# A change to a kernel

A Trainium2 kernel in raw Bass. Each change is traced through the code before it is run; then its result is given, and at the end why.

## The inputs

From the reference program:

~~~python
D_MODEL = 1024
BATCH = 1
SEQ = 256
DEPTH = 2
D_FF = 2816
DN_HEADS = 4
DN_HEAD_DIM = 128
DN_KEY_DIM = DN_HEADS * DN_HEAD_DIM
DN_VAL_DIM = DN_HEADS * DN_HEAD_DIM
DN_CONV = 4
DN_CHUNK = 64
CV_CHANNELS = 512
CV_KERNEL = 31
MLA_HEADS = 4
MLA_Q_LORA = 384
MLA_KV_LORA = 256
MLA_NOPE = 128
MLA_ROPE = 64
MLA_V = 128
ATTN_BLOCK = 128
ROPE_THETA = 10000.0
N_BRANCHES = 3
DEEPNORM_ALPHA = (2 * DEPTH) ** 0.25
DEEPNORM_BETA = (8 * DEPTH) ** -0.25
NORM_EPS = 1e-5
IN_SIZES = (DN_KEY_DIM, DN_KEY_DIM, DN_VAL_DIM, DN_VAL_DIM, DN_HEADS, DN_HEADS,
            2 * CV_CHANNELS, MLA_Q_LORA, MLA_KV_LORA, MLA_ROPE, N_BRANCHES * D_MODEL)
D_IN = sum(IN_SIZES)
N_MIXERS = 2
CONV_WIDTH = 3
ATTN_GROUPS = ((128, 1), (512, 4), (2048, 16))
N_GROUPS = len(ATTN_GROUPS)
HEADS_PER_GROUP = 5
HEAD_DIM = 64
ATTN_WIDTH = N_GROUPS * HEADS_PER_GROUP * HEAD_DIM
N_EXPERTS = 8
TOP_K = 2
D_FF_EXPERT = 2816
RMS_EPS = 1e-6
N_EVEN = (DEPTH + 1) // 2
N_ODD = DEPTH // 2
def setup_inputs(seed=0):
    out = dict(first_inputs(seed))
    for name, value in second_inputs(seed + 1).items():
        if name != "x":
            out[name + "_2"] = value
    return out
def setup_inputs(seed=0):
    import zlib
    import numpy as np
    out = dict(_drawn_inputs(seed))
    spreads = {}
    factors = {'b_gate': 8.0,
     'dn_a_log': 2.888,
     'dn_norm_w': 18.223,
     'cv_glu_b': 7.794,
     'cv_dw_b': 6.033,
     'cv_ln_g': 8.0,
     'cv_ln_b': 8.0,
     'cv_b_pw2': 4.579,
     'mla_q_norm_w': 8.0,
     'mla_kv_norm_w': 8.0}
    for name, (base, spread) in spreads.items():
        noise = np.random.default_rng([zlib.crc32(name.encode()), seed]).standard_normal(out[name].shape)
        drawn = base * np.exp(spread * noise) if base else spread * noise
        out[name] = jnp.asarray(drawn.astype(out[name].dtype))
    for name, factor in factors.items():
        out[name] = (out[name] * factor).astype(out[name].dtype)
    return out
~~~

## The kernel

This version passes the check below. Parts that the changes do not touch are left out, as marked.

~~~python
from contextlib import ExitStack
import numpy as np
import concourse.bass as bass
from concourse import mybir
F32 = mybir.dt.float32
F32R = mybir.dt.float32r
I32 = mybir.dt.int32
ALU = mybir.AluOpType
ACT = mybir.ActivationFunctionType
AX = mybir.AxisListType
P = 128
SEQ, D, DEPTH = 256, 1024, 2
TT = SEQ // P
KD = D // P
FF, FSTEP = 2816, 256
NS = FF // FSTEP
FB = FSTEP // P
# ... lines 18 to 29 left out
PANEL = 512
KR_COLS, LAST_COLS = 192, 200
GATE_PANELS = 3 * D // PANEL
AH, AD, AG, AJ = 15, 64, 3, 5
AW = AH * AD
# ... lines 35 to 64 left out
SECOND_PANELS = (
# ... lines 66 to 77 left out
SECOND_COLUMNS, SECOND_ROWS = (1, 2, 3, 4, 5), (9, 10, 11, 12, 13)
# ... lines 79 to 86 left out
E_WIDTH, E_STEPS = 512, 6
# ... lines 88 to 90 left out
E_AT = (2 * DEPTH + 1) * NS
# ... lines 92 to 114 left out
def build(nc, a, out):
    with ExitStack() as ctx:
# ... lines 117 to 140 left out
        HT = sb("HT", [P, KD, SEQ])
        ffn_tmp = sb("ffn_tmp", [P, 2 * FB * SEQ])
# ... lines 143 to 167 left out
        small = sb("small", [P, 328])
# ... lines 169 to 177 left out
        banks = ctx.enter_context(nc.psum_tensor("banks", [P, 8, 512], F32))
# ... lines 179 to 183 left out
        gate_parts, up_parts, down_parts = parts(6144, 2048, KD, FSTEP), parts(10240, 2048, KD, FSTEP), parts(14336, 2048, FB, D)
        x_parts, unit_parts = parts(2048, 2048, KD, SEQ), parts(0, 512, FB, SEQ)
        last_down_parts, last_unit_parts = parts(6144, 2048, FB, D), parts(10240, 512, FB, SEQ)
        slot_x_parts, slot_unit_parts = parts(18432, 1024, KD, P), parts(20480, 512, E_WIDTH // P, P)
        def expert_shape(name):
            cols = expert_cols(int(name[1]))
# ... lines 190 to 198 left out
        def expert_parts(name):
            return [expert_high(name), expert_tile(name, True)]
# ... lines 201 to 306 left out
        gate_done, up_done, down_done = sem("gate_done"), sem("up_done"), sem("down_done")
        gate_high, up_high, down_high = sem("gate_high"), sem("up_high"), sem("down_high")
        gate_low, up_low, down_low = sem("gate_low"), sem("up_low"), sem("down_low")
        x_high, x_low = sem("x_high"), sem("x_low")
        unit_ready, unit_high = sem("unit_ready"), sem("unit_high")
        silu_done, act_ready, mod_used = sem("silu_done"), sem("act_ready"), sem("mod_used")
# ... lines 313 to 361 left out
        expert_used, expert_hi, expert_lo = gate_done, gate_high, gate_low
# ... lines 363 to 365 left out
        def expert_done(i, name, before=False):
            return i * E_LOADS + load_number(name) + 1 - (E_LOADS if before else 0)
        def expert_half(i, name, h, before=False):
            return E_BASE + expert_done(i, name, before) * 2 - 1 + h
# ... lines 370 to 380 left out
        def second_half(q):
            use, h = SECOND_SPLITS[q // 2], q % 2
            cols = SECOND_PANELS[use][1][0][4]
# ... lines 384 to 394 left out
        def _(sp):
# ... lines 396 to 399 left out
            def gate_load(gate, n, s):
                sp.wait_ge(gate_low, n + s + 1)
                sp.dma_start(gate_w[:], gate[:, :, columns(s % NS if isinstance(s, int) else s)]).then_inc(gate_in, 16)
            def up_load(up, n, s):
                sp.wait_ge(up_low, n + s + 1)
                sp.dma_start(up_w[:], up[:, :, columns(s % NS if isinstance(s, int) else s)]).then_inc(up_in, 16)
# ... lines 406 to 465 left out
            def panel_load(pieces, parity, l=None, use_name=None):
                at = 0
                for name, r0, nr, c0, cols in pieces:
                    k = -(-nr // P)
                    src = a[name][bass.ds(l, 1), r0:r0 + nr, c0:c0 + cols] if l is not None else a[name][0:1, r0:r0 + nr, c0:c0 + cols]
                    if nr % P:
                        dst = panel[parity][0:nr, at:at + cols]
                        src = src.rearrange("o p n -> p (o n)")
                    elif use_name == "rope_decay":
                        c = slice(0, KR_COLS) if cols == KR_COLS else slice(KR_COLS, LAST_COLS)
                        dst = v3(panel[parity], 0, k, LAST_COLS)[:, :, c]
                        src = src.rearrange("o (k p) n -> p (o k) n", p=P)
                    else:
                        dst = v3(panel[parity], at, k, cols)
                        src = src.rearrange("o (k p) n -> p (o k) n", p=P)
                    sp.dma_start(dst, src).then_inc(panel_in[parity], 16)
                    at += k * cols
            def split_load(pieces, use, l):
                name, r0, nr, c0, cols = pieces[0]
                src = a[name][bass.ds(l, 1), r0:r0 + nr, c0:c0 + cols].rearrange("o (k p) n -> p (o k) n", p=P)
                dst = v3(panel[use % 2], 0, KD, cols)
                for h, landed_half in enumerate((panel_in, panel_in_second)):
# ... lines 488 to 493 left out
            def second_split_load(pieces, use):
                name, r0, nr, c0, cols = pieces[0]
                src = a[name][0:1, r0:r0 + nr, c0:c0 + cols].rearrange("o (k p) n -> p (o k) n", p=P)
                dst = v3(panel[use % 2], 0, KD, cols)
                for h, landed_half in enumerate((panel_in, panel_in_second)):
                    if use in SECOND_COLUMNS and use >= 2:
                        sp.wait_ge(pair_done, DEPTH * 22 + 2 * (use - 2) + h + 1)
                    elif use in SECOND_ROWS and use - 2 in SECOND_ROWS and cols <= SECOND_PANELS[use - 2][1][0][4]:
# ... lines 502 to 506 left out
            def norm_loads(which, l):
                sp.dma_start(row_g[:], row(a[which + "_g"][bass.ds(l, 1), :])).then_inc(norm_in, 16)
                sp.dma_start(row_b[:], row(a[which + "_b"][bass.ds(l, 1), :])).then_inc(norm_in, 16)
# ... lines 510 to 535 left out
            for l in range(DEPTH):
# ... lines 537 to 543 left out
                for use, (use_name, pieces) in enumerate(MIXER_PANELS):
# ... lines 545 to 552 left out
                ffn_loads(of_layer("ffn2_w_gate", l), of_layer("ffn2_w_up", l), of_layer("ffn2_w_down", l), n + NS,
                          (mod[:, 1].rearrange("o (k p) n -> p (o k) n", p=P), l * 2 + 1), lambda: norm_loads("ln3", l))
            for use, (name, pieces) in enumerate(SECOND_PANELS):
# ... lines 556 to 563 left out
            first = [a[name][0, 0:1].rearrange("o (k p) n -> p (o k) n", p=P) for name in ("moe_w_gate_2", "moe_w_up_2")]
            c = slice(E_START[0], E_START[0] + E_WIDTH)
            second_panel_read(len(SECOND_PANELS))
            for h, landed_half in enumerate((expert_in, expert_in_second)):
                sp.dma_start(half_of(expert_tile("g0"), h), half_of(first[0], h)[:, :, c]).then_inc(landed_half[E_SLOT["g0"]], 16)
            sp.wait_ge(grow_done, 4)
            for h, landed_half in enumerate((expert_in, expert_in_second)):
                sp.dma_start(half_of(expert_tile("u0"), h), half_of(first[1], h)[:, :, c]).then_inc(landed_half[E_SLOT["u0"]], 16)
# ... lines 572 to 577 left out
            def expert_fetch(i, name, sources):
                s = int(name[1])
                source = sources["gud".index(name[0])]
                c = slice(E_START[s], E_START[s] + expert_cols(s))
                src = source[:, c.start // P:c.stop // P, :] if name[0] == "d" else source[:, :, c]
                for h, landed_half in enumerate((expert_in, expert_in_second)):
                    sp.wait_ge(expert_used, expert_half(i, E_AFTER[name], 1 if name in E_NARROW else h,
                                                        E_ORDER.index(E_AFTER[name]) >= E_ORDER.index(name)))
                    sp.dma_start(half_of(expert_tile(name), h), half_of(src, h)).then_inc(landed_half[E_SLOT[name]], 16)
            with sp.Fori(0, last_item) as i:
# ... lines 588 to 591 left out
                expert_fetch(i, "g0", following)
                expert_fetch(i, "d5", sources)
                expert_fetch(i, "u0", following)
# ... lines 595 to 604 left out
        def _(pool):
            def keep(tile, op, pattern, base, step, fill):
                pool.drain()
                nc.gpsimd.affine_select(out=tile, in_=tile, pattern=pattern, compare_op=op, fill=fill, base=base,
                                        channel_multiplier=step)
# ... lines 610 to 642 left out
            for l in range(DEPTH):
# ... lines 644 to 653 left out
                for first in (l * FFN_LAYER + NS, l * FFN_LAYER + FFN_LAYER)[:2 if l + 1 < DEPTH else 1]:
                    for i, half in enumerate((slice(0, KD // 2), slice(KD // 2, KD))):
                        pool.wait_ge(gate_high, first * 2 + i + 1)
                        last = nc.gpsimd.tensor_tensor(gate_parts[1][:, half, :], gate_w[:, half, :], gate_parts[0][:, half, :].bitcast(F32), ALU.subtract)
                    last.then_inc(gate_low, 1)
            pool.wait_ge(angle_ready, 1)
            nc.gpsimd.memset(band[:, 0, :, :], 0.0)
            keep(band[:, 0, 1, :], ALU.is_ge, [[1, P]], 0, -1, MASKED)
            for g in range(AG):
                for i in (0, 2):
# ... lines 664 to 669 stand in the diff
        def split_mm(out, w, x, start, stop):
            mm(out, w[0], x[0], start=start, stop=False)
            mm(out, w[0], x[1], start=False, stop=False)
            return mm(out, w[1], x[0], start=False, stop=stop)
        def ffn_in(bank, weights):
            for f in range(FB):
                for k in range(KD):
                    last = split_mm(banks[:, bank, f * SEQ:(f + 1) * SEQ], [w[:, k, f * P:(f + 1) * P] for w in weights],
                                    [v[:, k, :] for v in x_parts], k == 0, k == KD - 1)
            return last
        def ffn_gate(pe, n, s, ffn_in=ffn_in):
            pe.wait_ge(gate_low, n + s + 2)
            pe.wait_ge(silu_done, n + s + 1)
            ffn_in(4, gate_parts).then_inc(gate_done, 1)
# ... lines 684 to 692 left out
        def ffn_down_last(pe, n):
            for t in range(TT):
                for s, units, weights in ((NS - 2, unit_parts, down_parts), (NS - 1, last_unit_parts, last_down_parts)):
# ... lines 696 to 698 left out
                    for f in range(FB):
                        last = down_block(units, weights, f, t, False, s == NS - 1 and f == FB - 1)
                    if t == TT - 1:
                        last.then_inc(down_done, 1)
                    elif s == NS - 1:
                        last.then_inc(tile_done, 1)
        def ffn_down(pe, n, s, first=False, final=False, units=unit_parts, weights=down_parts, width=SEQ):
            pe.wait_ge(down_low, n + s + 2)
            pe.wait_ge(act_ready, n + s + 1)
            for f in range(FB):
# ... lines 709 to 717 stand in the diff
            ffn_down(pe, n, 0, first=True)
            with pe.Fori(2, NS - 1) as s:
                ffn_gate(pe, n, s)
                ffn_up(pe, n, s)
                ffn_down(pe, n, s - 1)
            ffn_gate(pe, n, NS - 1)
            ffn_up(pe, n, NS - 1)
            ffn_down_last(pe, n)
        def gather_pe(pe, i, in_halves=False):
            pe.wait_ge(pick_ready, i + 1)
            for b in range(KD):
                for t in range(TT):
                    last = mm(banks[:, 6 + b // 4, (b % 4) * P:(b % 4 + 1) * P], x_norm[:, t, b * P:(b + 1) * P], pick[:, t, :],
                              start=t == 0, stop=t == TT - 1)
# ... lines 732 to 750 stand in the diff
        def expert_turn_pe(pe, s, step):
            pe.wait_ge(unit_ready, step + 2)
            for f in range(expert_cols(s) // P):
                last = turn(banks[:, 3, f * P:(f + 1) * P], ffn_tmp[:, E_WIDTH + f * P:E_WIDTH + (f + 1) * P])
            last.then_inc(turned, 1)
        def expert_down_pe(pe, i, s, step, skipped=0):
            pe.wait_ge(act_ready, step + 1)
            w = expert_parts(f"d{s}")
# ... lines 759 to 762 left out
            if s == E_STEPS - 1:
                pe.wait_ge(expert_lo, expert_half(i, f"d{s}", 1))
# ... lines 765 to 769 left out
                last.then_inc(expert_used, 2 + skipped)
            else:
                for h in range(2):
                    pe.wait_ge(expert_lo, expert_half(i, f"d{s}", h))
# ... lines 774 to 776 left out
                    last.then_inc(expert_used, 1)
        def expert_pe(pe, i, final=False):
            at = E_AT + i * E_STEPS
            expert_gate_pe(pe, i, 1, at + 2)
# ... lines 781 to 788 left out
            for s in range(2, E_STEPS):
                expert_gate_pe(pe, i, s, at + s + 1)
                expert_turn_pe(pe, s - 1, at + s - 1)
                expert_up_pe(pe, i, s, at + s + 1)
                if s == E_STEPS - 2 and not final:
# ... lines 794 to 796 left out
            if not final:
                pe.wait_ge(x_low, (i + 1 + FFNS) * 2 + 2)
                expert_gate_pe(pe, i, 0, at + E_STEPS + 1)
            expert_down_pe(pe, i, E_STEPS - 1, at + E_STEPS - 1, 2 if final else 0)
            if not final:
# ... lines 802 to 804 left out
            if not final:
                pe.wait_ge(x_ready, SECOND_END[1] + i + 2)
            for t in range(TT):
                for c in range(2):
                    bank = banks[:, (2, 6)[t] + c, :]
                    mm(bank, weighT[:, t, :], slot_out[:, c * 512:(c + 1) * 512], start=True, stop=False)
                    last = mm(bank.rearrange("p (a b) -> p a b", a=4), weighT[:, t, :], slot_rest(c), start=False, stop=True)
                last.then_inc(scattered, 1)
        def spin(bank, n):
            for _ in range(n):
                mm(banks[:, bank, :], ident[:], level[:, 0:4, :].rearrange("p i c -> p (i c)"), start=True, stop=True)
        def mod_pe(pe, m, columns, blocks=range(24)):
            pe.wait_ge(mod_summed, m + 1)
            for i, b in enumerate(blocks):
# ... lines 819 to 839 left out
        act_fn = nc.scalar.activation
        def panel_high(act, n, s, landed_, done, tile, weights, high):
            act.wait_ge(landed_, (n + s) * 16 + 16)
            act.wait_ge(done, n + s + 1)
            for half in halves(tile):
                act_fn(weights[0][:, half, :], tile[:, half, :], ACT.Copy).then_inc(high, 1)
        def halves(tile):
            k = tile.shape[1] // 2
            return slice(0, k), slice(k, 2 * k)
        def gate_act(act, n, s):
            panel_high(act, n, s, gate_in, gate_done, gate_w, gate_parts, gate_high)
# ... lines 851 to 854 left out
        def turned_tile(t):
            bank = (6, 4)[t]
            return banks[:, bank:bank + 2, :].rearrange("p h (j c) -> p (h j) c", j=4)
        def turned_act(act, before):
            act.wait_ge(turned, before + 2)
            act_fn(x_parts[0][:, :, 0:P], turned_tile(0), ACT.Copy).then_inc(x_high, 1)
            for half, done in ((slice(0, 4), x_half), (slice(4, 8), x_high)):
                act.wait_ge(turned, before + 2 + half.stop // 4)
                act_fn(x_parts[0][:, half, P:], turned_tile(1)[:, half, :], ACT.Copy).then_inc(done, 1)
# ... lines 864 to 876 stand in the diff
                    gate_act(act, n, s + 1)
                    up_act(act, n, s + 1)
                    down_act(act, n, s)
# ... lines 880 to 888 stand in the diff
            tile, high = expert_tile(name), expert_high(name)
            at = E_ORDER.index(name) - 3
            whole = E_ORDER[at] in E_NARROW and name not in E_NARROW
            for h in which:
                half = halves(tile)[h]
                landed_half, base = ((expert_in, E_IN), (expert_in_second, [0] + [DEPTH] * 5))[h]
                act.wait_ge(landed_half[E_SLOT[name]], base[E_SLOT[name]] + (i * loads + own + extra) * 16 + 16)
                act.wait_ge(expert_used, expert_half(i, E_ORDER[at], 1 if whole else h, at < 0))
                act_fn(high[:, half, :], tile[:, half, :], ACT.Copy).then_inc(expert_hi, 1 if h else 1 + skipped)
        def expert_silu_act(act, i, s, step, width):
            act.wait_ge(expert_used, expert_half(i, f"g{s}", 1))
            act.wait_ge(unit_ready, step + 1)
            act_fn(ffn_tmp[:, 0:width], banks[:, 4, 0:width], ACT.Silu).then_inc(silu_done, 1)
        def expert_unit_act(act, s, step):
            blocks = expert_cols(s) // P
            act.wait_ge(turned, E_TURNED + step + 1 - E_AT)
            act_fn(slot_unit_parts[0][:, 0:blocks, :], banks[:, 3, 0:blocks * P].rearrange("p (f c) -> p f c", f=blocks),
                   ACT.Copy).then_inc(unit_high, 1)
        def expert_act(act, i, weigh_act, gathered_act, slots_act, last=False):
            at = E_AT + i * E_STEPS
# ... lines 909 to 919 left out
            final = E_STEPS - 1
            expert_silu_act(act, i, final, at + final, expert_cols(final))
            expert_unit_act(act, final - 1, at + final - 1)
            if not last:
                expert_high_act(act, i, "g0", which=(0,))
                act.wait_ge(expert_used, expert_half(i, f"u{final}", 1))
                x_high_act(act, slot_x_parts, P)
                expert_high_act(act, i, "g0", which=(1,))
            expert_high_act(act, i, f"d{final}", 2 if last else 0)
            expert_unit_act(act, final, at + final)
            if not last:
                expert_high_act(act, i, "u0")
                expert_silu_act(act, i, 0, at + E_STEPS, E_WIDTH)
            slots_act(i)
            if not last:
                expert_high_act(act, i + 1, "g1")
# ... lines 936 to 942 left out
        def ht_act(act, before, t):
            for half in range(2):
                act.wait_ge(turned, before + 2 * t + half + 1)
                act_fn(HT[:, 4 * half:4 * half + 4, t * P:(t + 1) * P],
                       banks[:, (6, 0)[t] + half, :].rearrange("p (b c) -> p b c", b=4), ACT.Copy).then_inc(ht_ready, 1)
        tt, ts, stt = nc.vector.tensor_tensor, nc.vector.tensor_scalar, nc.vector.scalar_tensor_tensor
# ... lines 949 to 952 left out
        def mod_vec(dve, m, j, cols):
            dve.wait_ge(mod_in, (m * MOD_UNITS + j) * 16 + 16)
            ts(mod_sum[:, cols], mod_w[:, 0, :], misc_col[:, 0:1], None, ALU.mult)
            for k in range(1, KD):
                dve.drain()
                stt(mod_sum[:, cols], mod_w[:, k, :], misc_col[:, k:k + 1], mod_sum[:, cols], ALU.mult, ALU.add)
            dve.drain().then_inc(mod_used, 1)
        def panel_low(dve, n, s, high, tile, weights, low):
            for i, half in enumerate(halves(tile)):
                dve.wait_ge(high, (n + s) * 2 + i + 1)
                last = tt(weights[1][:, half, :], tile[:, half, :], weights[0][:, half, :].bitcast(F32), ALU.subtract)
            last.then_inc(low, 1)
        def gate_vec(dve, n, s):
            panel_low(dve, n, s, gate_high, gate_w, gate_parts, gate_low)
        def up_vec(dve, n, s):
# ... lines 968 to 977 stand in the diff
            dve.wait_ge(x_half, f + 1)
            tt(x_parts[1][:, 0:4, P:], turned_tile(1)[:, 0:4, :], x_parts[0][:, 0:4, P:].bitcast(F32), ALU.subtract)
            dve.wait_ge(x_high, f * 2 + 2)
            tt(x_parts[1][:, 4:8, P:], turned_tile(1)[:, 4:8, :], x_parts[0][:, 4:8, P:].bitcast(F32), ALU.subtract).then_inc(x_low, 1)
        def unit_vec(dve, n, s, width):
            dve.wait_ge(silu_done, n + s + 2)
            dve.wait_ge(up_done, n + s + 2)
            tt(v3(ffn_tmp, FB * SEQ, width), ffn_tmp[:, 0:width], banks[:, 5, 0:width], ALU.mult).then_inc(unit_ready, 1)
        def ffn_vec(dve, n, m=None):
            def step(s, final=False):
                if not final:
                    gate_vec(dve, n, s + 1)
                if m is not None and not final:
                    mod_vec(dve, m, s + 1, bass.ds(s * MOD_COLS + MOD_COLS, MOD_COLS))
                elif m is not None:
                    mod_vec(dve, m, NS, slice(NS * MOD_COLS, 3 * D))
                    dve.drain().then_inc(mod_summed, 1)
                dve.drain()
                if final:
                    panel_low(dve, n, s, down_high, down_w, last_down_parts, down_low)
                unit_vec(dve, n, s, FB * SEQ)
                if not final:
                    up_vec(dve, n, s + 1)
                    down_vec(dve, n, s)
                units = last_unit_parts if final else unit_parts
                dve.wait_ge(unit_high, n + s + 1)
                tt(units[1], act_t, units[0].bitcast(F32), ALU.subtract).then_inc(act_ready, 1)
            up_vec(dve, n, 0)
            if m is not None:
                mod_vec(dve, m, 0, slice(0, MOD_COLS))
            gate_vec(dve, n, 1)
            unit_vec(dve, n, 0, FB * SEQ)
            up_vec(dve, n, 1)
            if m is not None:
                mod_vec(dve, m, 1, slice(MOD_COLS, 2 * MOD_COLS))
            down_vec(dve, n, 0)
            dve.wait_ge(unit_high, n + 1)
            tt(unit_parts[1], act_t, unit_parts[0].bitcast(F32), ALU.subtract).then_inc(act_ready, 1)
            with dve.Fori(1, NS - 1) as s:
                step(s)
            step(NS - 1, True)
        def expert_low_vec(dve, i, name, skipped=0, which=(0, 1)):
            tile, rest, high = expert_tile(name), expert_tile(name, True), expert_high(name)
            for h in which:
                half = halves(tile)[h]
                dve.wait_ge(expert_hi, (E_AT + expert_done(i, name)) * 2 - 1 + h)
                tt(rest[:, half, :], tile[:, half, :], high[:, half, :].bitcast(F32), ALU.subtract).then_inc(expert_lo, 1 if h else 1 + skipped)
        def expert_unit_vec(dve, i, s, step, width):
            dve.wait_ge(silu_done, step + 2)
            dve.wait_ge(expert_used, expert_half(i, f"u{s}", 1))
            tt(ffn_tmp[:, E_WIDTH:E_WIDTH + width], ffn_tmp[:, 0:width], banks[:, 5, 0:width], ALU.mult).then_inc(unit_ready, 1)
        def expert_rest_vec(dve, s, step):
            blocks = expert_cols(s) // P
            dve.wait_ge(unit_high, step + 1)
            tt(slot_unit_parts[1][:, 0:blocks, :], banks[:, 3, 0:blocks * P].rearrange("p (f c) -> p f c", f=blocks),
               slot_unit_parts[0][:, 0:blocks, :].bitcast(F32), ALU.subtract).then_inc(act_ready, 1)
        def expert_vec(dve, i, last=False):
            at = E_AT + i * E_STEPS
            expert_low_vec(dve, i, "u1")
            for s in range(1, E_STEPS - 1):
                expert_rest_vec(dve, s - 1, at + s - 1)
                if s == 1:
                    expert_low_vec(dve, i, "d0")
                expert_low_vec(dve, i, f"g{s + 1}")
                expert_unit_vec(dve, i, s, at + s, expert_cols(s))
                expert_low_vec(dve, i, f"u{s + 1}")
                expert_low_vec(dve, i, f"d{s}")
            final = E_STEPS - 1
            expert_rest_vec(dve, final - 1, at + final - 1)
            if not last:
                expert_low_vec(dve, i, "g0", which=(0,))
            expert_unit_vec(dve, i, final, at + final, expert_cols(final))
            if not last:
                x_low_vec(dve, i + FFNS + 1, slot_x_parts, P)
                expert_low_vec(dve, i, "g0", which=(1,))
            expert_low_vec(dve, i, f"d{final}", 2 if last else 0)
            expert_rest_vec(dve, final, at + final)
            if last:
                slots_vec(dve, i)
            else:
                expert_low_vec(dve, i, "u0")
                slots_vec(dve, i)
                expert_low_vec(dve, i + 1, "g1")
                expert_unit_vec(dve, i, 0, at + E_STEPS, E_WIDTH)
        def slots_vec(dve, i):
            for c in range(2):
                dve.wait_ge(slots_taken, USED_END + i * 2 + c + 1)
                last = tt(slot_rest(c), banks[:, c, :].rearrange("p (a b) -> p a b", a=4),
                          slot_out[:, c * 512:(c + 1) * 512].bitcast(F32).rearrange("p (a b) -> p a b", a=4), ALU.subtract)
            last.then_inc(slots_split, 1)
        def layer_norm(dve, m, scale, whole):
            for t in range(TT):
# ... lines 1070 to 1081 left out
                stt(H[:, t, :], H[:, t, :], moments[:, t, 0:1], row_g[:], ALU.subtract, ALU.mult)
# ... lines 1083 to 1090 left out
        def mixer_pe(pe, l):
# ... lines 1092 to 1101 left out
            def projection_half(use, first_pair, j):
                weights = half_ready(2 * SPLIT_USES.index(use) + j)
                bank = pair_bank(first_pair + j)
                for half in range(2):
                    for k in range(KD):
                        last = split_mm(bank[:, half * SEQ:(half + 1) * SEQ], [w[:, k, half * P:(half + 1) * P] for w in weights],
                                        [v[:, k, :] for v in x_parts], k == 0, k == KD - 1)
# ... lines 1109 to 1112 left out
            def turn_tile(t, bank):
                pe.wait_ge(norm_done, l * 6 + 2 + t + 1)
                for half in range(2):
                    for j in range(4):
                        b = 4 * half + j
                        last = turn(banks[:, bank + half, j * P:(j + 1) * P], H[:, t, b * P:(b + 1) * P])
                    last.then_inc(turned, 1)
            def project_tile(tile, j, t):
                for half in range(2):
                    c = (2 * j + half) * P
                    for k in range(KD):
                        last = mm(banks[:, 4 + j, half * SEQ + t * P:half * SEQ + (t + 1) * P], tile[:, k, c:c + P],
                                  HT[:, k, t * P:(t + 1) * P], start=k == 0, stop=k == KD - 1)
# ... lines 1126 to 1145 left out
            def row_halves(use, bank):
                for h in range(2):
                    weights = half_ready(2 * SPLIT_USES.index(use) + h)
                    for t in range(TT):
                        for j in range(4):
                            k = 4 * h + j
                            last = split_mm(banks[:, bank + t, :], [v[:, k, t * P:(t + 1) * P] for v in x_parts],
# ... lines 1153 to 1158 left out
            for t in range(TT):
                for k in range(KD):
                    last = mm(small_bank[:, LAST_COLS * t:LAST_COLS * (t + 1)], HT[:, k, t * P:(t + 1) * P], tile[:, k, :],
# ... lines 1162 to 1168 left out
            for which in range(2):
                for t in range(TT):
                    for h in range(HEADS):
                        last = turn(banks[:, 2 * which + t, h * HD:(h + 1) * HD], conv[:, 4 * which + h, t * P:(t + 1) * P])
# ... lines 1173 to 1266 left out
            def out_pair(bank, tile, src, kb, j):
                out_half(bank, tile, src, kb, j, 0)
                out_half(bank, tile, src, kb, j, 1).then_inc(y_done, 1)
# ... lines 1270 to 1302 left out
            for b in range(QB + KVB):
                bank = (0, 0, 1, 2, 2)[b]
# ... lines 1305 to 1401 left out
        def mixer_act(act, l):
# ... lines 1403 to 1406 left out
            def high(q):
# ... lines 1408 to 1427 left out
            copy(x_parts[0], HT[:]).then_inc(half_high, 1)
# ... lines 1429 to 1547 left out
            for b in range(QB + KVB):
                bank, at = (0, 0, 1, 2, 2)[b], (0, SEQ, 0, 0, SEQ)[b]
# ... lines 1550 to 1583 left out
        def mixer_vec(dve, l):
# ... lines 1585 to 1588 left out
            def low(first, last):
                for q in range(first, last):
                    raw_, rest, high = mix_half(q)
                    dve.wait_ge(half_high, l * MIX_SPLITS + q + 2)
                    tt(rest, raw_, high.bitcast(F32), ALU.subtract).then_inc(half_low, 1)
            dve.wait_ge(half_high, l * MIX_SPLITS + 1)
            tt(x_parts[1], HT[:], x_parts[0].bitcast(F32), ALU.subtract).then_inc(mix_low, 1)
# ... lines 1596 to 1724 left out
            tt(inv8, one(ident[:]).to_broadcast([P, TT * HEADS, P]), inv8, ALU.subtract).then_inc(inv_start, 1)
# ... lines 1726 to 1740 left out
            for i in range(5):
                for t in range(TT):
# ... lines 1743 to 1747 left out
                    tt(f, f, banks[:, t, :], ALU.subtract).then_inc(step_done, 1)
# ... lines 1749 to 1781 left out
            for c in range(4):
                t, r = c // 2, slice((c % 2) * CHUNK, (c % 2 + 1) * CHUNK)
                if c:
                    dve.wait_ge(read_done, l * 3 + c)
                    tt(v_new[r, t, :, :].rearrange("p h c -> p (h c)"), u_tok[r, t, :, :].rearrange("p h c -> p (h c)"),
                       banks[r, 0, :], ALU.subtract).then_inc(v_new_ready, 1)
# ... lines 1788 to 1823 left out
            for t in range(TT):
                q = banks[:, 3, t * SEQ:(t + 1) * SEQ].rearrange("p (h c) -> p h c", h=HEADS)
                k = lora[:, t, QL + KVL:704].rearrange("p (o c) -> p o c", o=1)
                for heads, src, dsts in ((HEADS, q, (q_rot[:, t, :, :],)), (1, k, (k_rot[:, t, 0:1, :], k_rot[:, t, 1:2, :]))):
# ... lines 1828 to 1837 left out
                    for dst in dsts:
                        tt(dst[:, :, 0:HALF], part_[0], part_[1], ALU.subtract)
# ... lines 1840 to 1867 left out
        FFNS = 2 * DEPTH + 1
        PAIRS, TAKEN = DEPTH * 22, DEPTH * 23
        @block.tensor
        def _(pe):
            for s in (gate_done, up_done, down_done):
# ... lines 1873 to 1879 left out
            for l in range(DEPTH):
# ... lines 1881 to 1887 left out
                ffn_pe(pe, n + NS, l * 2 + 1)
# ... lines 1889 to 1915 left out
            for j in range(2):
                for half in range(2):
                    c = (2 * j + half) * P
                    for k in range(KD):
                        last = mm(banks[:, 4 + j, half * SEQ:(half + 1) * SEQ], tile[:, k, c:c + P], HT[:, k, :],
# ... lines 1921 to 1946 left out
            ffn_pe(pe, FFN2, FFNS - 1)
            norm_pe(2)
            tile = v3(panel_ready(8), 0, KD, PANEL)
            for t in range(TT):
                for k in range(KD):
                    last = mm(banks[:, 4 + t, 0:PANEL], HT[:, k, t * P:(t + 1) * P], tile[:, k, :], start=k == 0, stop=k == KD - 1)
                last.then_inc(pair_done, 1)
            pe.wait_ge(mix_low, DEPTH + 2)
            for use in SECOND_ROWS:
                i = 2 * (use - 8)
                cols = SECOND_PANELS[use][1][0][4]
                if i >= 4:
                    pe.wait_ge(pair_taken, TAKEN + 8 + i - 2)
                for h in range(2):
                    weights = second_half_ready(2 * SECOND_SPLITS.index(use) + h)
                    for t in range(TT):
                        for j in range(4):
                            k = 4 * h + j
                            last = split_mm(banks[:, 4 + (i + t) % 4, 0:cols], [v[:, k, t * P:(t + 1) * P] for v in second_x_parts],
# ... lines 1966 to 1981 left out
            for h in range(AH):
# ... lines 1983 to 1987 left out
                r, b = slice((h % 2) * AD, (h % 2 + 1) * AD), h // 2
# ... lines 1989 to 2028 left out
            for t in range(TT):
                for k in range(KD):
                    last = mm(banks[:, 6, t * NE:(t + 1) * NE], HT[:, k, t * P:(t + 1) * P], router[:, k, :], start=k == 0, stop=k == KD - 1)
# ... lines 2032 to 2034 left out
            for t in range(TT):
                mm(banks[:, 7, t * NE:(t + 1) * NE], prefix[:], chosen[:, t, :], start=True, stop=t == 0)
                if t:
                    mm(banks[:, 7, t * NE:(t + 1) * NE], ones[:], chosen[:, 0, :], start=False, stop=True)
            for t in range(TT):
                mm(banks[:, 7, 16:16 + NE], ones[:], chosen[:, t, :], start=t == 0, stop=t == TT - 1)
            mm(banks[:, 6, 0:P], ones[:], prefix[:], start=True, stop=True).then_inc(counted, 1)
            spin(5, 10)
# ... lines 2043 to 2049 stand in the diff
            expert_pe(pe, last_item, True)
        @block.scalar
        def _(act):
            act.drain().then_inc(silu_done, 1)
            act.wait_ge(setup_turned, 1)
            act_fn(mod_bias[:], banks[:, 3, 0:P], ACT.Copy)
            act_fn(misc_col[:, 0:8], banks[:, 3, P:P + 8], ACT.Silu)
            act_fn(misc_col[:, 8:32], banks[:, 3, P + 8:P + 32], ACT.Copy)
            act_fn(small[:, 320:324], banks[:, 3, 160:164], ACT.Copy).then_inc(col_ready, 1)
            for l in range(DEPTH):
# ... lines 2060 to 2073 left out
                gate_act(act, n + NS, 0)
                std_act(act, l * LN_LAYER + 2, LN_EPS, [1])
                turned_act(act, l * 12 + 8)
                ffn_act(act, n + NS)
                std_act(act, l * LN_LAYER + 3, 4 * LN_EPS, [0])
                if l + 1 < DEPTH:
                    act.wait_ge(down_done, n + 2 * NS + 1)
# ... lines 2081 to 2096 left out
            def norm_act(j):
                for q in (0, 2):
                    act.wait_ge(turned, 4 * (NORMS + j) + q + 1)
                    for half in range(2):
                        b = 2 * q + half
                        last = act_fn(HT[:, b, :], banks[:, 4 + q, half * SEQ:(half + 1) * SEQ], ACT.Identity,
# ... lines 2103 to 2105 left out
            def norm_high_act(j):
                for q in range(4):
# ... lines 2108 to 2110 left out
                    for half in range(2):
                        b = 2 * q + half
                        last = act_fn(x_parts[0][:, b, :], banks[:, 4 + q, half * SEQ:(half + 1) * SEQ], ACT.Identity,
                                      scale=mod_scale[:, b:b + 1], bias=mod_col[:, 24 * j + b:24 * j + b + 1])
                    if q % 2:
                        last.then_inc(x_high, 1)
# ... lines 2117 to 2120 left out
            def second_high(q):
# ... lines 2122 to 2126 left out
                first = 2 * len(SECOND_COLUMNS)
                if q >= first + 3:
                    rows_free(act, SECOND_SPLITS[(q - 3) // 2], (q - 3) % 2)
                elif 3 <= q < first:
# ... lines 2131 to 2133 left out
            def second_x_high(j):
                act.wait_ge(ht_ready, 4 * (DEPTH + 1 + j))
                act_fn(second_x_parts[0], HT[:], ACT.Copy).then_inc(half_high, 1)
# ... lines 2137 to 2156 left out
            for i in range(12):
# ... lines 2158 to 2167 left out
                cols = min(PANEL, 2 * AW - PANEL * use) if i < 8 else AW // 2
                dst = a_qk[:, t, use * PANEL:use * PANEL + cols] if i < 8 else a_v[:, t, (use - 4) * cols:(use - 3) * cols]
                act_fn(dst, banks[:, 4 + i % 4, 0:cols], ACT.Copy).then_inc(pair_taken, 1)
            def blocks_act(dst, bank, q):
                if q < 3:
                    return act_fn(dst[:, 2 * q:2 * q + 2, :], banks[:, bank, :].rearrange("p (a b) -> p a b", a=2), ACT.Copy)
                act_fn(dst[:, 6, :], banks[:, bank, 0:SEQ], ACT.Copy)
                return act_fn(dst[0:AW % P, 7, :], banks[0:AW % P, bank, SEQ:], ACT.Copy)
# ... lines 2176 to 2193 left out
            def gathered_blocks(blocks):
                for b in blocks:
                    last = act_fn(HT[:, b, 0:P], banks[:, 6 + b // 4, (b % 4) * P:(b % 4 + 1) * P], ACT.Identity,
# ... lines 2197 to 2202 left out
            def slots_act(i):
                act.wait_ge(down_done, i + FFNS * NS + 2)
                act_fn(slot_out[:, 0:512], banks[:, 0, :], ACT.Copy).then_inc(slots_taken, 1)
                act.wait_ge(expert_used, expert_half(i, "d5", 1))
# ... lines 2207 to 2210 left out
            expert_high_act(act, -1, "g0")
            expert_high_act(act, -1, "u0", 2)
            act.wait_ge(plan_ready, 1)
            last_item = act.value_load(plan[0:1, ITEMS:ITEMS + 1], min_val=3, max_val=ITEMS - 2)
            for h, half in enumerate(halves(HT)):
# ... lines 2216 to 2220 left out
                act_fn(slot_x_parts[0][:, half, :], HT[:, half, 0:P], ACT.Copy).then_inc(x_high, 1)
            expert_high_act(act, 0, "g1")
            expert_silu_act(act, -1, 0, E_AT, E_WIDTH)
            with act.Fori(0, last_item) as i:
# ... lines 2225 to 2228 left out
        def _(dve):
            for s in (gate_low, up_low, down_low, unit_ready, mod_used):
# ... lines 2231 to 2245 left out
            for l in range(DEPTH):
# ... lines 2247 to 2253 left out
                layer_norm(dve, l * LN_LAYER + 1, 2 * ALPHA, (down_done, n + NS + 1))
# ... lines 2255 to 2257 left out
                ffn_vec(dve, n + NS, l * 2 + 1)
# ... lines 2259 to 2287 left out
            def second_low(first, last):
                for q in range(first, last):
                    raw_, rest, high = second_half(q)
                    dve.wait_ge(half_high, DEPTH * MIX_SPLITS + q + (2 if q < 2 * len(SECOND_COLUMNS) else 3))
                    tt(rest, raw_, high.bitcast(F32), ALU.subtract).then_inc(half_low, 1)
            def second_x_low(j):
                dve.wait_ge(half_high, DEPTH * MIX_SPLITS + (1 if j == 0 else 2 + 2 * len(SECOND_COLUMNS)))
                tt(second_x_parts[1], HT[:], second_x_parts[0].bitcast(F32), ALU.subtract).then_inc(mix_low, 1)
            second_x_low(0)
            second_low(0, 3)
            for g in (1, 2):
# ... lines 2299 to 2302 left out
                ts(hot, hot, 1.0, -MASKED, ALU.subtract, ALU.mult)
# ... lines 2304 to 2310 left out
            for i in range(4):
                two = slice(2 * i, 2 * i + 2)
# ... lines 2313 to 2325 left out
            for i in range(4):
                two = slice(2 * i, 2 * i + 2)
# ... lines 2328 to 2338 left out
            dve.wait_ge(x_high, (FFNS - 1) * 2 + 1)
            norm_vec(1, (0, 1))
            dve.drain()
            x_low_vec(dve, FFNS - 1)
# ... lines 2343 to 2347 left out
            dve.wait_ge(down_done, FFN2 + NS + 1)
# ... lines 2349 to 2354 left out
            for t in range(TT):
# ... lines 2356 to 2369 left out
                tt(dst[:, :, 0:HALF], p0, p1, ALU.subtract)
                tt(dst[:, :, HALF:], p2, p3, ALU.add).then_inc(a_rotated, 1)
            dve.wait_ge(setup_done, 1)
            def blocks_vec(dst, bank, q):
                if q < 3:
                    return nc.vector.tensor_copy(dst[:, 2 * q:2 * q + 2, :], banks[:, bank, :].rearrange("p (a b) -> p a b", a=2))
                nc.vector.tensor_copy(dst[:, 6, :], banks[:, bank, 0:SEQ])
                return nc.vector.tensor_copy(dst[0:AW % P, 7, :], banks[0:AW % P, bank, SEQ:])
# ... lines 2378 to 2389 left out
            for t in range(TT):
                own = a_neg[:, t * AH:(t + 1) * AH]
                low = a_low[:, t * AJ:(t + 1) * AJ]
                nc.vector.tensor_reduce(low, own.rearrange("p (g j) -> p j g", g=AG), AX.X, ALU.min)
                dve.drain()
                tt(a_up[:, t * AH:(t + 1) * AH].rearrange("p (g j) -> p g j", g=AG), low.rearrange("p (o j) -> p o j", o=1).to_broadcast([P, AG, AJ]),
                   own.rearrange("p (g j) -> p g j", g=AG), ALU.subtract)
# ... lines 2397 to 2412 left out
            for t in range(TT):
                for i, heads in enumerate((8, AH - 8)):
                    c = slice(8 * i * AD, (8 * i + heads) * AD)
# ... lines 2416 to 2451 left out
            tt(r_exp, r_second, r_first, ALU.subtract).then_inc(route_exp, 1)
# ... lines 2453 to 2465 left out
            for step, src, dst in ((1, passes, more), (2, more, end_item), (4, end_item, more)):
                dve.drain()
                nc.vector.tensor_copy(dst[:, 0:step], src[:, 0:step])
                tt(dst[:, step:], src[:, step:], src[:, 0:NE - step], ALU.add)
# ... lines 2470 to 2472 left out
            tt(first_item, end_item, passes, ALU.subtract)
# ... lines 2474 to 2477 left out
            def pick_expert(out_, src):
                tt(item_tmp, item_hot, by_expert(src), ALU.mult)
                dve.drain()
                nc.vector.tensor_reduce(out_, item_tmp, AX.X, ALU.add)
# ... lines 2482 to 2494 left out
            tt(item_pass, count_up[:, 0:ITEMS], item_pass, ALU.subtract)
# ... lines 2496 to 2501 left out
                for t in range(TT):
                    last = ts(weigh[:, t, :], count_up, mod_sum[:, bass.ds(256 + t * ITEMS + i, 1)], None, ALU.is_equal)
                last.then_inc(weigh_ready, 1)
            def pick_vec(i):
                for t in range(TT):
                    last = ts(pick[:, t, :], count_up, mod_sum[:, bass.ds(256 + t * ITEMS + i, 1)], None, ALU.is_equal)
                last.then_inc(pick_ready, 1)
            dve.drain().then_inc(sum_done, 2)
# ... lines 2510 to 2515 stand in the diff
            nc.vector.reciprocal(r_w1, r_w1)
            dve.drain()
            tt(r_exp, r_exp, r_w1, ALU.mult)
            tt(r_hot1, r_hot1, wide(r_w1, TT, NE), ALU.mult)
            dve.drain()
            tt(r_hot2, r_hot2, wide(r_exp, TT, NE), ALU.mult)
# ... lines 2522 to 2536 stand in the diff
                    b = (2, 6)[t]
                    stt(experts_sum[:, t, :], banks[:, b:b + 2, :].rearrange("p b c -> p (b c)"), mod_sum[:, bass.ds(288 + t * ITEMS + i, 1)],
                        experts_sum[:, t, :], ALU.mult, ALU.add).then_inc(sum_done, 1)
            with dve.Fori(0, last_item) as i:
                expert_vec(dve, i)
                sum_vec(i)
                weigh_vec(i + 1)
                pick_vec(i + 2)
# ... lines 2545 to 2578 left out
~~~

## The check

Each version is built for the chip and then run in the instruction-level simulator with its race detector on. The run must end, and the outputs must be finite and agree with the reference within bounds. A version can fail by a data race, a semaphore race, a deadlock, NaN or inf, wrong values, a read of memory that it has not written, or a refusal by the build. The simulator fills memory that was never written with NaN and refuses most reads of bytes that still belong to an earlier tile. The race detector takes semaphore waits and drains, with what follows from them, as order. Queue order serves between TensorE's matmuls and transposes, except in the row-tile case below; on another engine it does not order a compute instruction's write after an earlier compute instruction's read, whatever the distance. It also counts as data races, when nothing orders them, two engines on one PSUM bank and 32-partition quadrant, reads included; two matmuls from different row tiles of one tiling mode into one bank and quadrant; and two Pool instructions in which different Q7 cores both read or both write the same 16 partitions, the cores being counted from each operand's start partition. A wait on an engine's compute instruction covers its earlier compute instructions. Most reads of SBUF or PSUM bytes last written under another tensor's name are refused, padding included.

## Change 1, to the kernel above

~~~diff
--- before.py
+++ after.py
@@ -664,6 +664,7 @@
                     keep(band[:, g, i, :], ALU.is_ge, [[-1, P]], 0, 1, MASKED)
             pool.drain().then_inc(setup_done, 1)
         mm = nc.tensor.matmul
+        FIRST_BANK = 1
         def turn(out, tile):
             k = tile.shape[0]
             return nc.tensor.transpose(out, tile, ident[0:k, 0:k])
@@ -709,9 +710,23 @@
                 for t in range(width // P):
                     last = down_block(units, weights, f, t, first and f == 0, final and f == FB - 1)
             last.then_inc(down_done, 1)
+        def ffn_gate_first(pe, n, x_done):
+            pe.wait_ge(gate_low, n + 2)
+            pe.wait_ge(silu_done, n + 1)
+            pe.wait_ge(x_high, x_done)
+            high, low = gate_parts
+            for f in range(FB):
+                out_, cols = banks[:, FIRST_BANK, f * SEQ:(f + 1) * SEQ], slice(f * P, (f + 1) * P)
+                for k in range(KD):
+                    mm(out_, high[:, k, cols], x_parts[0][:, k, :], start=k == 0, stop=False)
+                    mm(out_, low[:, k, cols], x_parts[0][:, k, :], start=False, stop=False)
+                if f == 0:
+                    pe.wait_ge(x_low, x_done)
+                for k in range(KD):
+                    last = mm(out_, high[:, k, cols], x_parts[1][:, k, :], start=False, stop=k == KD - 1)
+            last.then_inc(gate_done, 1)
         def ffn_pe(pe, n, f):
-            pe.wait_ge(x_low, f * 2 + 2)
-            ffn_gate(pe, n, 0)
+            ffn_gate_first(pe, n, f * 2 + 2)
             ffn_up(pe, n, 0)
             ffn_gate(pe, n, 1)
             ffn_up(pe, n, 1)
@@ -732,19 +747,30 @@
                 if in_halves and b == KD // 2 - 1:
                     last.then_inc(gathered, 1)
             last.then_inc(gathered, 1)
-        def expert_in_pe(pe, i, name, bank, skipped=0, first=False):
+        def expert_gate_first(pe):
+            high, low = expert_parts("g0")
+            for h in range(2):
+                pe.wait_ge(expert_lo, expert_half(-1, "g0", h))
+                pe.wait_ge(x_high, FFNS * 2 + h + 1)
+                for k in range(KD // 2 * h, KD // 2 * (h + 1)):
+                    mm(banks[:, 4, :], slot_x_parts[0][:, k, :], high[:, k, :], start=k == 0, stop=False)
+                    mm(banks[:, 4, :], slot_x_parts[0][:, k, :], low[:, k, :], start=False, stop=False)
+            for h in range(2):
+                pe.wait_ge(x_low, FFNS * 2 + h + 1)
+                for k in range(KD // 2 * h, KD // 2 * (h + 1)):
+                    last = mm(banks[:, 4, :], slot_x_parts[1][:, k, :], high[:, k, :], start=False, stop=k == KD - 1)
+                last.then_inc(expert_used, 1)
+        def expert_in_pe(pe, i, name, bank, skipped=0):
             w = expert_parts(name)
             cols = expert_cols(int(name[1]))
             for h in range(2):
                 pe.wait_ge(expert_lo, expert_half(i, name, h))
-                if first:
-                    pe.wait_ge(x_low, FFNS * 2 + h + 1)
                 for k in range(KD // 2 * h, KD // 2 * (h + 1)):
                     last = split_mm(banks[:, bank, 0:cols], [v[:, k, :] for v in slot_x_parts], [v[:, k, :] for v in w], k == 0, k == KD - 1)
                 last.then_inc(expert_used, 1 if h else 1 + skipped)
-        def expert_gate_pe(pe, i, s, step, first=False):
+        def expert_gate_pe(pe, i, s, step):
             pe.wait_ge(silu_done, step)
-            expert_in_pe(pe, i, f"g{s}", 4, first=first)
+            expert_in_pe(pe, i, f"g{s}", 4)
         def expert_up_pe(pe, i, s, step, skipped=0):
             pe.wait_ge(unit_ready, step)
             expert_in_pe(pe, i, f"u{s}", 5, skipped)
@@ -864,13 +890,13 @@
         def x_high_act(act, x=x_parts, width=SEQ):
             for half in halves(HT):
                 act_fn(x[0][:, half, :], HT[:, half, 0:width], ACT.Copy).then_inc(x_high, 1)
-        def silu_act(act, n, s, width):
+        def silu_act(act, n, s, width, bank=4):
             act.wait_ge(gate_done, n + s + 2)
             act.wait_ge(unit_ready, n + s + 1)
-            act_fn(ffn_tmp[:, 0:width], banks[:, 4, 0:width], ACT.Silu).then_inc(silu_done, 1)
+            act_fn(ffn_tmp[:, 0:width], banks[:, bank, 0:width], ACT.Silu).then_inc(silu_done, 1)
         def ffn_act(act, n):
-            def step(s, final=False):
-                silu_act(act, n, s, FB * SEQ)
+            def step(s, first=False, final=False):
+                silu_act(act, n, s, FB * SEQ, FIRST_BANK if first else 4)
                 if final:
                     panel_high(act, n, s, down_in, gate_done, down_w, last_down_parts, down_high)
                 else:
@@ -880,9 +906,10 @@
                 act.wait_ge(unit_ready, n + s + 2)
                 act_fn((last_unit_parts if final else unit_parts)[0], act_t, ACT.Copy).then_inc(unit_high, 1)
             up_act(act, n, 0)
-            with act.Fori(0, NS - 1) as s:
+            step(0, first=True)
+            with act.Fori(1, NS - 1) as s:
                 step(s)
-            step(NS - 1, True)
+            step(NS - 1, final=True)
         def expert_high_act(act, i, name, skipped=0, which=(0, 1)):
             loads, own = slot_loads(name)
             extra = 1 if E_SLOT[name] in (E_SLOT["g0"], E_SLOT["u0"]) else 0
@@ -968,10 +995,13 @@
             panel_low(dve, n, s, up_high, up_w, up_parts, up_low)
         def down_vec(dve, n, s):
             panel_low(dve, n, s, down_high, down_w, down_parts, down_low)
+        def x_low_half(dve, f, i, x=x_parts, width=SEQ):
+            half = halves(HT)[i]
+            dve.wait_ge(x_high, f * 2 + i + 1)
+            tt(x[1][:, half, :], HT[:, half, 0:width], x[0][:, half, :].bitcast(F32), ALU.subtract).then_inc(x_low, 1)
         def x_low_vec(dve, f, x=x_parts, width=SEQ):
-            for i, half in enumerate(halves(HT)):
-                dve.wait_ge(x_high, f * 2 + i + 1)
-                tt(x[1][:, half, :], HT[:, half, 0:width], x[0][:, half, :].bitcast(F32), ALU.subtract).then_inc(x_low, 1)
+            for i in range(2):
+                x_low_half(dve, f, i, x, width)
         def turned_vec(dve, f):
             dve.wait_ge(x_high, f * 2 + 1)
             tt(x_parts[1][:, :, 0:P], turned_tile(0), x_parts[0][:, :, 0:P].bitcast(F32), ALU.subtract).then_inc(x_low, 1)
@@ -2043,7 +2073,8 @@
             pe.wait_ge(plan_ready, 1)
             last_item = pe.value_load(plan[0:1, ITEMS:ITEMS + 1], min_val=3, max_val=ITEMS - 2)
             gather_pe(pe, 0, True)
-            expert_gate_pe(pe, -1, 0, E_AT + 1, True)
+            pe.wait_ge(silu_done, E_AT + 1)
+            expert_gate_first(pe)
             expert_up_pe(pe, -1, 0, E_AT + 1, 2)
             with pe.Fori(0, last_item) as i:
                 expert_pe(pe, i)
@@ -2510,6 +2541,7 @@
             last_item = dve.value_load(plan[0:1, ITEMS:ITEMS + 1], min_val=3, max_val=ITEMS - 2)
             pick_vec(0)
             expert_low_vec(dve, -1, "g0")
+            x_low_half(dve, FFNS, 0, slot_x_parts, P)
             dve.wait_ge(route_exp, 2)
             ts(r_w1, r_exp, 1.0, None, ALU.add)
             dve.drain()
@@ -2522,15 +2554,16 @@
             dve.drain()
             tt(v3(small, 256, TT, NE), r_hot1, r_hot2, ALU.add)
             dve.drain()
+            x_low_half(dve, FFNS, 1, slot_x_parts, P)
+            expert_low_vec(dve, -1, "u0", 2)
+            expert_low_vec(dve, 0, "g1", which=(0,))
             for t in range(TT):
                 pick_expert(item_gate[:, t, :], route[:, t * NE:(t + 1) * NE])
-            dve.drain()
-            x_low_vec(dve, FFNS, slot_x_parts, P)
-            expert_low_vec(dve, -1, "u0", 2)
+                if t == 0:
+                    expert_low_vec(dve, 0, "g1", which=(1,))
+                    expert_unit_vec(dve, -1, 0, E_AT, E_WIDTH)
             weigh_vec(0)
             pick_vec(1)
-            expert_low_vec(dve, 0, "g1")
-            expert_unit_vec(dve, -1, 0, E_AT, E_WIDTH)
             def sum_vec(i):
                 for t in range(TT):
                     dve.wait_ge(scattered, i * 2 + t + 1)
~~~

### Trace

1. The hunks, in order.
 - `FIRST_BANK = 1` is added.
 - `ffn_gate_first` puts the first gate product of each FFN in bank 1, with the `x_high` work before the `x_low` wait of f=0. `ffn_pe` drops its opening `x_low` wait.
 - `expert_gate_first` does the same for g0 in bank 4. The `first` flags go.
 - `silu_act` takes a bank, and `ffn_act` peels s=0 out of the loop.
 - `x_low_vec` is split into `x_low_half`.
 - PE calls the new first gate after an explicit `silu_done` wait.
 - On Vector, `x_low_half` 0 moves before the `route_exp` wait. Half 1, the u0 split and half of g1 move before `pick_expert`. The rest of g1 and the unit move between t=0 and t=1. A drain goes.

2. Numerics of `ffn_gate_first`. With SEQ=256, FB=2, KD=8, f=0 covers columns 0-255 of bank 1 and f=1 covers 256-511. For each f the first matmul has `start=k == 0`, then 15 more without start, then 8 with `x_parts[1]`, the last with stop. By the Trainium skill's PSUM page, a start clears the bits of the whole bank. The f=1 start comes after the f=0 group has finished, so no partial sum is overwritten. The products high·high, low·high, high·low are the three that `split_mm` made. The output is 512 fp32, one bank.

3. Are both x operands ready? `turned_act` increments `x_high` once for tile 0, `x_half` once, then `x_high` once, so `x_high` reaches f*2+2. The last increment covers the `x_half` instruction before it on Scalar. Low parts: `turned_vec` and `x_low_vec` both give two increments, and PE waits for f*2+2 before the first `x_parts[1]` read. f=1 follows in the same stream. Closed.

4. Does anything still read the destination? The old gate used bank 4, and `turned_tile(1)` is banks 4-5, read by `turned_vec` until `x_low`; an early write to bank 4 would collide. Bank 1 is outside banks 4-7. The next writes to banks 5 and 4, `ffn_up(pe, n, 0)` and `ffn_gate(pe, n, 1)`, follow the `x_low` wait in PE order.

5. Earlier users of bank 1: the residual sums that `layer_norm` takes. PE turns H only after norm results, and `x_high` follows those turns, so Vector reads before the norm are covered. Scalar reads before `x_high` are covered directly, `ht_act`'s bank 0+half included. The bank used by `mod_pe` and the exact residual reads are in omitted lines; no printed line puts a late reader on bank 1.

6. Later users of bank 1. `silu_act` for s=0 waits `gate_done` at n+2 and reads bank 1. `ffn_down(first=True)` waits `act_ready` n+1+..., which follows `unit_high`, `unit_ready`, and `silu_done`. So the down product cannot overwrite bank 1 before Silu reads it. `ffn_gate(n, 1)` waits `silu_done` n+2.

7. Scalar loop. s=0 is peeled with `first=True`, then s=1..NS-2 = 1..9, then s=10 with `final=True`. That is 11 steps, as before. The positional `True` formerly meant final; it is now named, so it does not select bank 1 at the end.

8. `expert_gate_first`. KD//2=4. First loop: k=0..3 after `expert_lo` half 0 and `x_high` FFNS*2+1=11; k=4..7 after 12. One start at k=0 only. Second loop: `x_low` 11, k=0..3, increment; `x_low` 12, k=4..7, stop at k=7, increment. Two `expert_used` increments, as before. The first increment comes after all reads of g0's half 0, high and low, and the second after half 1. Overwriters keyed on each half are therefore safe.

9. Bank 4 before `x_low`. Reads by Vector before `expert_low_vec(-1, "g0")` are covered by `expert_lo`; reads by Scalar are covered by `x_high`. `silu_done` E_AT+1 is kept. Bank 4 is not among the gather banks 6-7.

10. Deadlock check on the start-up chain. Vector: `pick_vec(0)`, g0 low, then a wait for `x_high` 11. Scalar: g0 high, u0 high, `plan_ready`, HT, `x_high`. PE gather needs only `pick_ready` 1. Nothing in that chain needs the later `route_exp` work in printed lines; Scalar's exponential answers an increment already issued. Then Vector: half 1, u0 low, g1 low half 0. g1 high on Scalar waits for g0's `expert_used`, which needs `x_low` 11 and 12, both already issued. No cycle.

11. Counter order. `expert_lo` goes g0, u0 (with 2 skipped), g1: unchanged. `x_low` half 0 then half 1: unchanged. `unit_ready` for E_AT waits `silu_done` E_AT+2 and u0's half 1. u0 on PE needs u0's low, already issued, and `unit_ready` E_AT+1 from before; Silu follows g1's high halves, already enabled. No cycle.

12. Is x low written over something live? `slot_x_parts[1]` sits at 19456-20479. Vector's wait on `x_high` goes through Scalar's gathered wait and PE's `pick_ready` wait, so it orders Vector's instructions before `pick_vec(0)`. HT and `slot_x_parts[0]` are written by Scalar before `x_high`.

13. The removed drain. `item_gate` is written by the reduce in `pick_expert` and consumed in `sum_vec`, seemingly through `mod_sum` at 288. `sum_vec` waits `scattered`, which PE raises after the weights that `weigh_ready` announces, and that follows both reduces. The order reaches the read. `route` is built before the `dve.drain()` that stays ahead of the loop.

14. `item_tmp` is read by the t=0 reduce and written by the t=1 multiply. The tail of `pick_expert` is omitted. The new code between them includes waits on g1 and `expert_used`, and takes no drain away from between the two.

15. Does `expert_unit_vec`, or the now earlier Silu into `ffn_tmp[:, 0:512]`, overwrite `item_tmp` or `item_hot`? Those addresses are in omitted lines. The printed routing columns are in `mod_sum` and `small`; nothing printed puts them in `ffn_tmp`.

16. `pick_vec(1)` rewrites `pick` after the `x_high` waits, which cover the gather's reads. `weigh_vec(0)` reads columns from before. Both remain ordered.

17. Forecast: the riskiest new access is the early write of bank 1, closed by `pe.wait_ge(x_high, x_done)` reaching back through the turns to the norms, and by `act_ready` ahead of the down product. Residual doubt lies in omitted bank and scratch addresses. The version should pass.

Verdict before the run: it passes the check (chance of passing: 73 in 100).

### Result

The version passed the check. It also gave the right result on a Trainium2 chip.

## Why change 1 passed

A near version failed with a data race:

~~~text
RaceCondition: Single-core race (core 0)
READ(small) without proper synchronization with prior op WRITE(small) which is DVE instruction #1980, but this READ is only synchronized with DVE instructions through #1979.
Prior Instruction I-14956 : DVE TensorTensor out=[dt.float32@small_set+256:[[328, 128], [1, 16]]] in=[dt.float32@small_set+176:[[328, 128], [1, 16]], dt.float32@small_set+192:[[328, 128], [1, 16]]] op=AluOpType.add 
Current Instruction I-14965 : DVE TensorTensor out=[dt.float32@mod_sum_set+128:[[3072, 128], [1, 128]]] in=[dt.float32@mod_sum_set:[[3072, 128], [1, 128]], dt.float32@small_set+256:[[328, 128], [0, 16], [1, 8]]] op=AluOpType.mult 
~~~

From that version to this one:

~~~diff
--- before.py
+++ after.py
@@ -2554,4 +2554,5 @@
             dve.drain()
             tt(v3(small, 256, TT, NE), r_hot1, r_hot2, ALU.add)
+            dve.drain()
             x_low_half(dve, FFNS, 1, slot_x_parts, P)
             expert_low_vec(dve, -1, "u0", 2)
~~~

The new Vector order puts `x_low_half(dve, FFNS, 1, ...)`, the u0 split and half of g1 between `tt(v3(small, 256, TT, NE), r_hot1, r_hot2, ALU.add)` and the first `pick_expert`, which reads that sum. The `dve.drain()` directly after the add is what orders the read.

The near version lacks only that drain. Its message names the add into `small_set+256` and the multiply `tt(item_tmp, item_hot, by_expert(src), ALU.mult)` reading `small_set+256`, synchronised only through #1979, while the write is #1980.

The waits placed between do not replace the drain. The half-1 `x_high` wait follows a gather released by `pick_vec(0)`, which precedes the add. The u0 and g1 half-0 waits likely rest on work older than the add too, as #1979 agrees.

The deciding rule, from the check's text and the message, is that a Vector read after a Vector write needs a drain or wait that covers the write. The Trainium skill's Vector engine page also says that the pipeline flush between operations does not make a same-engine read-after-write safe, but it reports one intervening operation as enough in its measurement. The near version has several, so harm on a chip is unclear (not run).

The trace in hindsight. The forecast was right. Step 13 reached the deciding line, "route is built before the `dve.drain()` that stays ahead of the loop", but in one clause and without naming the add or its read. Step 17 instead ranked "the early write of bank 1" as riskiest; the near run shows a break at the kept drain, though it does not rank the two. The counts hold: 15 matmuls without start, `x_high` 11 and 12, 11 FFN steps, 19456-20479. Steps 5, 12, 14 and 15 rested on left-out lines, and step 10 guessed at the exponential. The message settles step 15: `item_hot` and `item_tmp` are in `mod_sum` at 0 and 128, outside `ffn_tmp`. The pass settles the simulator side of the bank 1, `item_tmp` reuse and deadlock doubts.

To carry over. When independent Vector work is moved between a small write and its Vector reader, check that a drain still follows the write, or that some wait in between reaches the increment of the write itself or of a later Vector compute instruction; waits on older work do not count.
